# One hybrid attention, convolution and gated FFN layer over 384 tokens

A Trainium2 kernel in Tile, and a series of changes to it. Each change is traced through the code, then its result is given.

The kernel normalises 384 tokens, projects them, runs attention and a convolution branch, mixes the two, and ends with a gated FFN over column groups. Weights stream by DMA into `raw` tiles or slices of `res["raws"]`, ScalarE and VectorE split them into `hi` and `lo`, and TensorE adds three products per pair into PSUM banks. In the FFN, `step` issues at most one split per call and keeps a modelled clock `now`; `chain` and `work` place much of the remaining work in the code by that clock. The wrappers `V`, `A`, `G` and `S` chain the instructions issued through them, engine by engine, in code order, and Tile adds the waits for data and for slots. Most tags of pool `ffn` have one slot, so a tile's first write waits until the earlier tile of its tag has seen its last access.

## The inputs

The reference program's inputs, by name, type and shape:

~~~text
x_prompt: float32 [1, 256, 2048]
x_sample: float32 [8, 16, 2048]
cache_k: float32 [1, 8, 128, 8, 128]
cache_v: float32 [1, 8, 128, 8, 128]
cache_logf: float32 [1, 8, 128, 8]
state_conv: float32 [1, 8, 30, 1024]
state_ffn: float32 [1, 8, 2, 5632]
norm_mix_g: float32 [1, 2048]
w_in: float32 [1, 2048, 9224]
b_forget: float32 [1, 8]
conv_dw_w: float32 [1, 31, 1024]
conv_dw_b: float32 [1, 1024]
conv_ln_g: float32 [1, 1024]
conv_ln_b: float32 [1, 1024]
conv_pw_out: float32 [1, 1024, 2048]
q_norm_g: float32 [1, 128]
k_norm_g: float32 [1, 128]
w_att_out: float32 [1, 1024, 2048]
w_out: float32 [1, 2048, 2048]
norm_ffn_g: float32 [1, 2048]
w_up: float32 [1, 2048, 11264]
ffn_dw_w: float32 [1, 3, 5632]
ffn_dw_b: float32 [1, 5632]
w_down: float32 [1, 5632, 2048]
~~~

## The kernel

This version passes the check below. Parts that the changes do not touch are left out, as marked.

~~~python
from contextlib import ExitStack
import concourse.bass as bass
import concourse.tile as tile
from concourse import mybir
from concourse.masks import make_identity
from concourse._compat import with_exitstack
F32 = mybir.dt.float32
F32R = mybir.dt.float32r
AF = mybir.ActivationFunctionType
ALU = mybir.AluOpType
PSUM = bass.MemoryType.PSUM
ENG = mybir.EngineType
P = 128
DM = 2048
NT = 384
NTT = 3
H = 8
DC = 1024
CW = 31
DFF = 5632
EPS = 1e-6
NEG = -1e30
O_A, O_B, O_Q, O_K, O_V, O_GA, O_GB = 0, 1024, 2048, 3072, 4096, 5128, 7176
ATT_FIRST = 5
CONV_FIRST, CONV_LAG = 24, 17
LN_LAG = 0
SQ_LAG = 1
MIX_FIRST, MIX_EVERY = 2, 2
SPLIT_AHEAD, ATT_AHEAD, EVAC_AHEAD = 150, 250, 400
TURN_AHEAD = 100
R_FFN, R_DWB, R_LNG, R_LNB, R_FDB, R_QG, R_N = 0, 16, 24, 32, 40, 84, 85
WARM, FILL = 5, 2
@with_exitstack
def hybrid_step(
    ctx: ExitStack,
    tc: tile.TileContext,
    x_prompt, x_sample, cache_k, cache_v, cache_logf, state_conv, state_ffn,
    norm_mix_g, w_in, b_forget, conv_dw_w, conv_dw_b, conv_ln_g, conv_ln_b,
    conv_pw_out, q_norm_g, k_norm_g, w_att_out, w_out,
# ... lines 40 to 42 left out
):
    nc = tc.nc
    def pool(name, side="left", bufs=1, space=None):
        kw = dict(name=name, bufs=bufs, reuse_waits="tile")
        if space is not None:
            kw["space"] = space
        else:
            kw["side"] = side
        cm = tc.tile_pool(**kw)
        p = cm.__enter__()
        return p, lambda: cm.__exit__(None, None, None)
    cp, close_cp = pool("consts", side="right")
    rp, close_rp = pool("raw", side="right")
    wp, close_wp = pool("hi_lo")
    gp, close_gp = pool("acts")
    acc, close_acc = pool("acc", bufs=5, space=PSUM)
    misc, close_misc = pool("misc", bufs=3, space=PSUM)
    made = [0, 0, 2]
    banks, free = [], []
    def acc_tile():
        made[0] += 1
        return acc.tile([P, 512], F32, tag="acc", name="acc")
    def misc_tile():
        made[1] += 1
        return misc.tile([P, 512], F32, tag="misc", name="misc")
    def take():
        i = free.pop(0)
        t = banks[0].tile([P, 512], F32, tag=f"b{i}", bufs=1, name="bank")
        return i, t
    def give(b):
        free.append(b[0])
    def f(ap):
        return ap.bitcast(F32)
# ... lines 76 to 81 left out
    xs = [p_x0.tile([P, NTT, 512], F32, name=f"xs{n}") for n in range(4)]
    xin = [x_prompt[0, 0:P, :], x_prompt[0, P:2 * P, :], x_sample.rearrange("b t d -> (b t) d")]
    newest = {}
    def queued(d, chain=True):
        e = d.ins.engine
        if chain and e in newest:
            tc.add_manual_dep(d.ins, newest[e], mybir.DependencyInfo(
                mybir.DependencyClass.NoSync, mybir.DependencyReason.DATA), reason="queue")
        newest[e] = d.ins.name
    def load_x(c, n):
        cs = slice(c * P, (c + n) * P)
        o = c % 4 * P
        queued(nc.sync.dma_start(xs[c // 4][:, 0:2, o:o + n * P],
                                 x_prompt[0, :, cs].rearrange("(t p) d -> p t d", p=P)))
        queued(nc.sync.dma_start(xs[c // 4][:, 2, o:o + n * P], xin[2][:, cs]))
    ident = cp.tile([P, P], F32, name="ident")
    nc.gpsimd.memset(ident[:], 0.0)
    queued(nc.gpsimd.affine_select(out=ident[:], in_=ident[:], pattern=[[-1, P]], compare_op=ALU.not_equal, fill=1.0,
                                   base=0, channel_multiplier=1))
    def newton_rsqrt(r, s, m):
        queued(nc.scalar.activation(s, m, AF.Sqrt), in_first())
        nc.vector.reciprocal(r, s)
        tt(s, r, r, op=ALU.mult)
        tt(s, s, m, op=ALU.mult)
        ts(s, s, -0.5, 1.5, op0=ALU.mult, op1=ALU.add)
        tt(r, r, s, op=ALU.mult)
    def rsqrt(m, shape, p, tag):
        s = p.tile(shape, F32, tag=tag + "s", name=tag + "s")
        r = p.tile(shape, F32, tag=tag + "r", name=tag + "r")
        newton_rsqrt(r[:], s[:], m)
        return r
    def stream_tile():
        made[2] += bool(banks)
        i = made[2] % 6
        if i < 3:
            return rp.tile([P, 2, 512], F32, tag="raw", bufs=3, name="raw")
        return f(res["raws"][:]).rearrange("p x m t -> p (x m t)")[:, 1024 * (i - 3):1024 * (i - 2)].rearrange(
            "p (k n) -> p k n", k=2)
    def fetch_row(raw, srcs, k):
        for s in srcs:
            queued(nc.sync.dma_start(raw[:, k, :s.shape[-1]], s[:, k, :]))
    def fetch(srcs):
        raw = stream_tile()
        o = 0
        for s in srcs:
            n = s.shape[-1]
            queued(nc.sync.dma_start(raw[:, :, o:o + n], s), len(plan) >= v_last)
            o += n
        return raw, o
    def split_tiles():
        return [wp.tile([P, 2, 512], F32R, tag=tag, bufs=3, name=tag) for tag in ("hi", "lo")]
    def split_rows(hi, lo, raw, o, k):
        first = in_first()
        queued(nc.scalar.copy(hi[:, k, :o], raw[:, k, :o]), first)
        queued(tt(lo[:, k, :o], raw[:, k, :o], f(hi[:, k, :o]), op=ALU.subtract), first)
    def split(raw, o):
        hi, lo = split_tiles()
        split_rows(hi, lo, raw, o, slice(0, 2))
        return hi, lo
    plan = []
    def planned(w, k0, cols, nk, *more):
        for k in range(k0, k0 + nk, 2):
            for cl in (cols,) + more:
                plan.append([w[0, k * P:(k + 2) * P, c:c + n].rearrange("(k p) n -> p k n", p=P) for c, n in cl])
    def up_cols(g):
        return [[(512 * g, 512)], [(DFF + 512 * g, 512)]]
    V_COLS = [[(O_V + 344 * i, 344)] for i in range(3)]
    K_COLS = [[(O_K + 512 * i, 512)] for i in range(2)]
    Q_COLS = [[(O_Q + 512 * i, 512)] for i in range(2)]
    GLU_COLS = [[(O_B + 256 * g, 256), (O_A + 256 * g, 256)] for g in range(4)]
    GA_COLS = [[(O_GA + 512 * g, 512)] for g in range(4)]
    GB_COLS = [[(O_GB + 512 * g, 512)] for g in range(4)]
    N_COLS = [[(512 * g, 512)] for g in range(4)]
    FFN_PLAN = [("up", 0)]
# ... lines 156 to 158 left out
    WINO = tuple(range(1, 10))
    WINO_STEPS = [("s", 0), ("s", 1), ("b", 0), ("s", 2), ("s", 3), ("b", 2), ("c", 8), ("t", 0), ("c", 10), ("t", 1),
# ... lines 161 to 164 left out
    AO_PW = [("ao", 0), ("ao", 1), ("pw", 0), ("ao", 2), ("pw", 1), ("ao", 3), ("pw", 2), ("pw", 3)]
# ... lines 166 to 172 left out
            def two(k, cs):
                return [w_up[0, k * P:(k + 2) * P, cs].rearrange("(k p) n -> p k n", p=P)]
# ... lines 175 to 193 left out
    def in_first():
        return len(plan) >= v_last - 4
# ... lines 196 to 198 left out
    def after(units, fn):
        later.append([units, fn])
    def ahead(n):
        while plan and len(ready) < n:
            with tc.high_priority(offset=SPLIT_AHEAD):
                if x_left and (len(plan) - v_last) in range(3, 14, 2):
                    load_x(x_left.pop(0), 2)
                ready.append(operand(plan.pop(0)))
# ... lines 207 to 221 left out
    def grouped(tiles):
        def get(k):
            t = tiles[k // 4]
            return t[:, 0, k % 4, :], t[:, 1, k % 4, :]
        return get
# ... lines 227 to 234 left out
    def gemm(jobs, sides=(), wide=False):
        for js in jobs:
            js = js if isinstance(js, tuple) else (js,)
            for j in js:
                nb = 4 if j["kind"] == "A" else NTT
                if banks:
                    j["banks"] = [take() for _ in range(nb)]
                    j["ps"] = [b[1] for b in j["banks"]]
                else:
                    j["ps"] = [(misc_tile if i == 2 and (wide or j is not js[0]) else acc_tile)() for i in range(nb)]
            for j, k in [(j, k + i) for k in range(0, js[0]["nk"], 2) for j in js for i in range(2)]:
# ... lines 246 to 252 left out
                for m in range(nb):
                    s = slice(m * P, (m + 1) * P)
                    if j["kind"] == "A":
                        o = ps[m][:, :NT]
                        mm(o, hi[:, kk, s], ah, start=st, stop=False)
                        mm(o, hi[:, kk, s], al, start=False, stop=False)
# ... lines 259 to 275 left out
    def blocks(rows, put):
        src = rows.rearrange("p t (m b j) -> p b m t j", m=4, b=4)
        for b in range(4):
            for a in range(4):
                nc.vector.transpose(put(a, slice(32 * b, 32 * b + 32)), src[32 * a:32 * a + 32, b])
    def turn(rows, ft, p):
        tb = p.tile([P, 4, 4, NTT, 32], F32, tag="tb", bufs=1, name="tb")
        with tc.high_priority(offset=TURN_AHEAD):
# ... lines 284 to 286 left out
            for a in range(4):
                for q in range(4):
                    nc.sync.dma_start(ft[32 * q:32 * q + 32, a].rearrange("p m t j -> p (m t j)"),
                                      tb[32 * a:32 * a + 32, q].rearrange("p m t j -> p (m t j)"))
    def by_feature(dst):
        return lambda a, js: dst[js].rearrange("p m (t a i) -> p m t a i", t=NTT, a=4)[:, :, :, a]
    def drain(g):
        for _ in g:
            pass
    def job(kind, nk, act, evac, n=512, done=None):
        d = dict(kind=kind, nk=nk, act=act, evac=evac, n=n)
        if done is not None:
            d["done"] = done
        return d
    hT = [gp.tile([P, 2, 4, NT], F32R, tag=f"G{g}", name=f"hT{g}") for g in range(4)]
    gm = cp.tile([P, 16], F32, name="gm")
    gm_row = p_x0.tile([16, P], F32, name="gm_row")
    ssx = p_x0.tile([P, NTT, 4], F32, name="ssx")
    junk = p_x0.tile([P, 512], F32, name="junk")
# ... lines 306 to 328 left out
        def warm_up(n):
            for _ in range(n):
                mm(warm[:, :P], ident[:], ident[:], start=True, stop=True)
# ... lines 332 to 343 left out
    rs1 = cp.tile([P, NTT], F32, name="rs1")
    rs1b = cp.tile([P, NT], F32, name="rs1b")
    def diagonals(dg, r):
        for t in range(NTT):
            ts(dg[:, t, :], ident[:], r[:, t:t + 1], None, op0=ALU.mult)
        return dg
    def over_partitions(dg, dst):
        ps = misc_tile()
        for t in range(NTT):
            mm(ps[:, t * P:(t + 1) * P], ones[:], dg[:, t, :], start=True, stop=True)
        nc.scalar.copy(dst, ps[:, :NT])
    p_t, close_t = pool("attT", side="right")
    attT = p_t.tile([P, H, NT], F32, tag="T", name="attT")
    p_cv, close_cv = pool("conv", side="right")
    p_qkv, close_qkv = pool("qkv", side="right")
    vt = p_qkv.tile([P, NTT, 1032], F32, name="vt")
    kt = p_qkv.tile([P, NTT, 1024], F32, name="kt")
    qt = p_qkv.tile([P, NTT, 1024], F32, name="qt")
    vrow = p_x0.tile([P, P], F32, name="vrow")
# ... lines 363 to 366 left out
    kg = p_qkv.tile([P, P], F32, name="kg")
    queued(nc.gpsimd.dma_start(kg[:], k_norm_g[0].partition_broadcast(P)))
    bf = p_qkv.tile([P, H], F32, name="bf")
    queued(nc.gpsimd.dma_start(bf[:], b_forget[0].partition_broadcast(P)))
    ones = cp.tile([P, P], F32, name="ones")
    nc.gpsimd.memset(ones[:], 1.0)
    avg = cp.tile([P, P], F32, name="avg")
    nc.gpsimd.memset(avg[:], 1.0 / DC)
    gt = p_qkv.tile([P, P], F32, name="gt")
    nc.gpsimd.affine_select(out=gt[:], in_=ones[:], pattern=[[-1, P]], compare_op=ALU.is_ge, fill=0.0,
                            base=-1, channel_multiplier=1)
    uo = p_qkv.tile([P, 2 * P], F32, name="uo")
# ... lines 379 to 381 left out
    bm = p_qkv.tile([P, P], F32, name="bm")
# ... lines 383 to 386 left out
    mk = p_qkv.tile([P, 2, P], F32, name="mk")
# ... lines 388 to 395 left out
    col = cp.tile([P, R_N], F32, name="col")
    qgs = cp.tile([P, 1], F32, name="qgs")
    def small_columns():
        ps = misc_tile()
        tr(ps[:, :R_N], vrow[:R_N, :], ident[:R_N, :R_N])
        nc.vector.tensor_copy(col[:], ps[:, :R_N])
        ts(qgs[:], col[:, R_QG:R_QG + 1], float(P) ** -0.5, None, op0=ALU.mult)
    def first_norm():
# ... lines 404 to 422 left out
        mt = p_x0.tile([P, NTT], F32, name="mt")
# ... lines 424 to 432 left out
        dg = diagonals(p_x0.tile([P, NTT, P], F32, name="r1d"), rs1)
# ... lines 434 to 437 left out
    lg = p_qkv.tile([P, NTT, H], F32, name="lg")
    ssq = p_qkv.tile([P, 2, NTT, H], F32, name="ssq")
    def tok_job(dst, c0, n, sq):
        d = job("B", 16, ha, tok_evac(dst, c0, n))
        def post():
            for t in range(NTT):
                for h in range(c0 // P, (c0 + n) // P):
                    jk = p_qkv.tile([P, P], F32, tag="jk", bufs=2, name="jk")
                    nc.scalar.activation(jk[:], dst[:, t, h * P:(h + 1) * P], AF.Square,
                                         accum_out=ssq[:, sq, t, h:h + 1])
        d["post"] = post
        return d
    def tok_evac(dst, c0, n, shared=True):
        def ev(t, ps):
            if shared and t % 2:
                ts(dst[:, t, c0:c0 + n], ps[:, :n], rs1[:, t:t + 1], None, op0=ALU.mult)
            else:
                queued(nc.scalar.activation(dst[:, t, c0:c0 + n], ps[:, :n], AF.Identity, scale=rs1[:, t:t + 1]),
                       in_first())
        return ev
# ... lines 458 to 461 left out
    def tiny(name):
        return p_qkv.tile([P, NTT, H], F32, name=name)
# ... lines 464 to 483 left out
    lp = p_b.tile([P, 8, H], F32, name="lp")
    queued(nc.sync.dma_start(lp[:], cache_logf[0].rearrange("b p h -> p b h")))
    cwr = p_b.tile([124, 2, P], F32, name="cwr")
    queued(nc.sync.dma_start(
        cwr[:], conv_dw_w[0].rearrange("w (c p) -> (w c) p", p=P).rearrange("(i r) p -> r i p", i=2)))
    fwr = p_b.tile([66, 2, P], F32, name="fwr")
    queued(nc.sync.dma_start(
        fwr[:], ffn_dw_w[0].rearrange("w (c p) -> (w c) p", p=P).rearrange("(i r) p -> r i p", i=2)))
    cw = cp.tile([P, CW * 8], F32, name="cw")
    fw = cp.tile([P, 3 * 44], F32, name="fw")
    c_dr = p_dr.tile([H, 3 * P], F32, name="c_dr")
    d_dr = p_dr.tile([64, P], F32, name="d_dr")
    def bias_rows():
# ... lines 497 to 505 left out
        crow = p_b.tile([H, 3 * P], F32, name="crow")
# ... lines 507 to 513 left out
        drow = p_b.tile([64, P], F32, name="drow")
# ... lines 515 to 519 left out
    def head_rsqrt(a):
        ssf = ssq[:, a].rearrange("p t h -> p (t h)")
        ts(ssf, ssf, 1.0 / P, EPS, op0=ALU.mult, op1=ALU.add)
        return rsqrt(ssf, [P, NTT * H], p_qkv, f"rq{a}")[:].rearrange("p (t h) -> p t h", t=NTT)
# ... lines 524 to 531 left out
    def q_panel(n):
        blocks(qt[:, :, 512 * n:512 * (n + 1)], by_feature(attT[:, 4 * n:4 * n + 4]))
        for h in range(4 * n, 4 * n + 4):
            nc.scalar.activation(attT[:, h], attT[:, h], AF.Identity, scale=qgs[:])
    kT = qt[:].rearrange("p t n -> p (t n)").rearrange("p (h x) -> p h x", h=H)
    def k_panel(n):
        blocks(kt[:, :, 512 * n:512 * (n + 1)], by_feature(kT[:, 4 * n:4 * n + 4]))
# ... lines 539 to 554 left out
    qz = [p_att.tile([P, 4, 2, 48], F32, name=f"qz{i}") for i in range(2)]
    pz = [p_att.tile([P, 4, 2, 48], F32, name=f"pz{i}") for i in range(2)]
    for t_ in qz + pz:
        nc.gpsimd.memset(t_[:], 0.0)
    def by_stream(ap):
        return ap.rearrange("p (g r t) -> p g r t", g=4, r=2)
    def padded(t_, b):
        r = b % 2
        return t_[:, b // 2].rearrange("p r x -> p (r x)")[:, 32 * r:32 * r + 32]
    kcs, vcs, bss = {}, {}, {}
    def load_k(h):
        kc = kcs[h] = p_att.tile([P, 8 * P], F32, tag="kc", bufs=2, name="kc")
        for a in range(4):
            q = slice(32 * a, 32 * a + 32)
            nc.sync.dma_start(kc[q, :].rearrange("k (b j d) -> k b j d", b=8, j=4),
                              cache_k[0, :, :, h, q].rearrange("b (j k) d -> k b j d", j=4))
    def load_v(h):
        vc = p_att.tile([P, 8, P], F32, tag="vc", bufs=2, name="vc")
        nc.sync.dma_start(vc[:], cache_v[0, :, :, h, :].rearrange("b p d -> p b d"))
        vcs[h] = vc
    def load_b(h):
        bs = p_att.tile([P, 5 * P], F32, tag="bs", bufs=2, name="bs")
# ... lines 577 to 586 left out
    def head_past_keys(d):
        kTs = p_att.tile([P, 8, P], F32, tag="kTs", bufs=1, name="kTs")
        nc.vector.transpose(kTs[:].rearrange("p b k -> p (b k)"), kcs[d["h"]][:])
        d["kTs"] = kTs
    def head_operands(d):
        head_past_keys(d)
        d["bs"] = bss[d["h"]]
        nc.vector.tensor_copy(qz[d["h"] % 2][:, :, :, 0:16], by_stream(attT[:, d["h"], 2 * P:]))
    def head_scores(d):
# ... lines 596 to 606 left out
        pr = p_att.tile([P, 5 * P], F32, tag="pr", bufs=2, name="pr")
        mx = p_att.tile([P, 9], F32, tag="mx", bufs=2, name="mx")
# ... lines 609 to 618 left out
    def head_probs(d):
        pr = d["pr"]
        pT = p_att.tile([P, 4, P], F32, tag="pT", bufs=2, name="pT")
# ... lines 622 to 629 left out
    def head_out(d):
# ... lines 631 to 637 left out
        on = p_att.tile([P, P], F32, tag="on", bufs=2, name="on")
# ... lines 639 to 645 left out
    def head_last(d):
        ps = misc_tile()
        tr(ps[:, :P], d["on"][:], ident[:])
        nc.vector.tensor_copy(attT[:, d["h"], 2 * P:], ps[:, :P])
# ... lines 650 to 667 left out
    ut = p_cv.tile([P, 8, NT], F32, name="ut")
    sgb = [None, None]
    def glu_evac(g):
        def ev(m, ps):
            if m < 2:
                sgb[m] = p_att.tile([P, NT], F32, tag="sgb", bufs=2, name="sgb")
                tt(sgb[m][:], ps[:, :NT], rs1b[:], op=ALU.mult)
                nc.scalar.activation(sgb[m][:], sgb[m][:], AF.Sigmoid)
            else:
                u = ut[:, 2 * g + m - 2, :]
                tt(u, ps[:, :NT], rs1b[:], op=ALU.mult)
                nc.gpsimd.tensor_tensor(u, u, sgb[m - 2][:], op=ALU.mult)
        return ev
    sm = p_cv.tile([P, NT], F32, name="sm")
    sc = p_cv.tile([P, 8, 32], F32, name="sc")
    nc.gpsimd.memset(sc[:], 0.0)
    def conv():
        exts = {}
        def load_state(c):
            for a in range(4):
                o = c * P + 32 * a
                d = nc.sync.dma_start(sc[32 * a:32 * a + 30], state_conv[0, :, :, o:o + 32]
                                      .rearrange("b r d -> r b d"))
                if c == 0:
                    queued(d)
        def fill(c):
            ext = exts[c] = p_cv.tile([P, 24, 46], F32, tag="ext", bufs=2, name="ext")
# ... lines 695 to 701 left out
            su = p_cv.tile([P, 2, P], F32, tag="su", bufs=1, name="su")
# ... lines 703 to 744 left out
    aHL = [p_hl.tile([P, 2, 4, NT], F32R, name=f"aHL{i}") for i in range(2)]
    zt = [p_hl.tile([P, 2, 4, NT], F32R, name=f"zt{i}") for i in range(2)]
    p_sg, close_sg = pool("sig", side="right")
    sgA = p_sg.tile([P, NTT, DM], F32, name="sgA")
    sgB = p_sg.tile([P, NTT, DM], F32, name="sgB")
    for h in range(H):
        hi, lo = aHL[h // 4][:, 0, h % 4, :], aHL[h // 4][:, 1, h % 4, :]
        nc.scalar.copy(hi, attT[:, h, :])
        tt(lo, attT[:, h, :], f(hi), op=ALU.subtract)
    tc.keep_in_program_order(nc.gpsimd.dma_start(sample_conv[0, :, 0:14, :], state_conv[0, :, 16:30, :]))
    def cols_of(dst, t, n):
        return dst[:, t, n * 512:(n + 1) * 512]
    def sig_evac(dst, n):
        def ev(t, ps):
            nc.scalar.activation(cols_of(dst, t, n), ps[:], AF.Sigmoid, scale=rs1[:, t:t + 1])
        return ev
    def layer_norm():
        la, lb = (p_cv.tile([P, 2, NT], F32, tag="ext", bufs=2, name=f"ln{i}") for i in range(2))
        mu, r = la[:, 0, :], la[:, 1, :]
        vr = p_cv.tile([P, NTT], F32, name="vr")
        ps = misc_tile()
        mm(ps[:, :NT], avg[:], sm[:], start=True, stop=True)
        nc.scalar.copy(mu, ps[:, :NT])
        yield
        yield
# ... lines 770 to 801 left out
    def conv_branch():
        yield from conv_steps
        for _ in range(LN_LAG):
            yield
        yield from layer_norm()
    ln_steps = conv_branch()
    gemm([job("B", 16, ha, sig_evac(sg, n)) for sg in (sgA, sgB) for n in range(4)], [ln_steps], wide=True)
    def ao_evac(n):
        def ev(t, ps):
            b = cols_of(sgB, t, n)
            tt(b, ps[:], b, op=ALU.mult)
        return ev
    def ao_job(n):
        return job("B", 8, grouped(aHL), ao_evac(n))
    gemm([ao_job(n) for _, n in AO_PW[:2]], [ln_steps], wide=True)
    drain(ln_steps)
    mix = [gp.tile([P, 2, 4, NT], F32R, tag=f"G{g}", name=f"mix{g}") for g in range(4)]
    def pw_evac(n):
        def ev(t, ps):
            a = cols_of(sgA, t, n)
            tt(a, ps[:], a, op=ALU.mult)
            tt(a, a, cols_of(sgB, t, n), op=ALU.add)
        return ev
    def mix_chunk(c):
        ps = misc_tile()
        for t in range(NTT):
            tr(ps[:, t * P:(t + 1) * P], sgA[:, t, c * P:(c + 1) * P], ident[:])
        hi, lo = mix[c // 4][:, 0, c % 4, :], mix[c // 4][:, 1, c % 4, :]
        nc.scalar.copy(hi, ps[:, :NT])
        tt(lo, ps[:, :NT], f(hi), op=ALU.subtract)
    mixT = p_t.tile([P, 8, NT], F32, tag="T", name="mixT")
    def mix_panel(n):
        mT = mixT[:, 4 * (n % 2):4 * (n % 2) + 4]
        blocks(sgA[:, :, 512 * n:512 * (n + 1)], by_feature(mT))
        for m in range(4):
            hi, lo = mix[n][:, 0, m, :], mix[n][:, 1, m, :]
            nc.scalar.copy(hi, mT[:, m])
            tt(lo, mT[:, m], f(hi), op=ALU.subtract)
    def pw_done(n):
        def done():
            if n < 3:
                mix_panel(n)
            else:
                for m in range(4):
                    after(MIX_FIRST + MIX_EVERY * m, lambda c=4 * n + m: mix_chunk(c))
        return done
    gemm([ao_job(n) if what == "ao" else job("B", 8, grouped(zt), pw_evac(n), done=pw_done(n))
          for what, n in AO_PW[2:]], wide=True)
    res = {}
    def open_resid():
        close_sg()
        close_cv()
        close_t()
        close_hl()
        p_xg, res["close_xg"] = pool("xg")
        res["xg"] = [p_xg.tile([P, 2, 4, NT], F32R, name=f"xg{g}") for g in range(4)]
        res["sums"] = [p_xg.tile([P, 2, 5, 2, P], F32R, name=f"sums{n}") for n in range(2)]
        p_r, res["close_r"] = pool("resid", side="right")
        res["y"] = y = p_r.tile([P, NTT, DM], F32, name="y")
        res["rs2"] = p_r.tile([P, NTT], F32, name="rs2")
        res["ss2"] = p_r.tile([P, NTT, 4], F32, name="ss2")
        res["f"], res["close_f"] = pool("ffn", side="right")
        for n in range(4):
            cs = slice(n * 512, (n + 1) * 512)
            nc.sync.dma_start(y[:, 0:2, cs], x_prompt[0, :, cs].rearrange("(t p) d -> p t d", p=P))
            nc.sync.dma_start(y[:, 2, cs], xin[2][:, cs])
    after(MIX_FIRST + 3 * MIX_EVERY + 1, open_resid)
    def wo_evac(n):
        def ev(t, ps):
            ys = cols_of(res["y"], t, n)
            tt(ys, ps[:], ys, op=ALU.add)
            jk = res["f"].tile([P, 4, 4, NTT, 32], F32, tag="tb", bufs=1, name="jk2")
            nc.scalar.activation(jk[:].rearrange("p a b c d -> p (a b c d)")[:, 0:512], ys, AF.Square,
                                 accum_out=res["ss2"][:, t, n:n + 1])
        return ev
    def norm_panel(n):
        xg = res["xg"][n]
        yT = res["f"].tile([P, 4, NT], F32, tag="uT", bufs=1, name="yT")
        blocks(res["y"][:, :, 512 * n:512 * (n + 1)], by_feature(yT))
        for m in range(4):
            nc.scalar.activation(yT[:, m], yT[:, m], AF.Identity, scale=col[:, R_FFN + 4 * n + m:R_FFN + 4 * n + m + 1])
        nc.scalar.copy(xg[:, 0], yT[:])
        tt(xg[:, 1], yT[:], f(xg[:, 0]), op=ALU.subtract)
        if n < KP // 2:
            x = yT[:].rearrange("p (k c) (t i) -> p k c t i", c=2, t=NTT)
            tm = row_tile("ur")[:].rearrange("p t n -> p (t n)")[:, 0:10 * P].rearrange("p (s k i) -> p s k i", s=5, k=2)
            tt(tm[:, 0], x[:, :, 0, 1], x[:, :, 1, 1], op=ALU.add)
            tt(tm[:, 1], tm[:, 0], x[:, :, 0, 0], op=ALU.subtract)
            tt(tm[:, 2], x[:, :, 0, 1], x[:, :, 0, 0], op=ALU.subtract)
            tt(tm[:, 3], x[:, :, 1, 0], tm[:, 1], op=ALU.subtract)
            tt(tm[:, 4], x[:, :, 0, 2], x[:, :, 1, 2], op=ALU.add)
            sums = res["sums"][n]
            nc.scalar.copy(sums[:, 0], tm)
            tt(sums[:, 1], tm, f(sums[:, 0]), op=ALU.subtract)
        else:
            if "diff" not in res:
                res["diff"] = row_tile("gr")
            df = diff_rows(n)
            tt(df, yT[:, :, 0:P], yT[:, :, P:2 * P], op=ALU.subtract)
    KP = 4
    def row_tile(tag):
        return res["f"].tile([P, NTT, 512], F32, tag=tag, bufs=1, name=tag)
    def diff_rows(n):
        o = 4 * P * (n - KP // 2)
        return res["diff"][:].rearrange("p t n -> p (t n)")[:, o:o + 4 * P].rearrange("p (m i) -> p m i", m=4)
    def diff_of(n, part):
        d = res["dHL"][:, part].rearrange("p m x -> p (m x)")
        o = 4 * P * (n - KP // 2)
        return d[:, o:o + 4 * P].rearrange("p (m i) -> p m i", m=4)
    def split_diff(n):
        nc.scalar.copy(diff_of(n, 0), diff_rows(n))
        tt(diff_of(n, 1), diff_rows(n), f(diff_of(n, 0)), op=ALU.subtract)
    def wo_done(n):
        def done():
            if n == 3:
                res["dHL"] = gp.tile([P, 2, 4, NT], F32R, tag="G3", name="dHL")
# ... lines 918 to 924 left out
    def second_norm():
        p_f, ss2, rs2 = res["f"], res["ss2"], res["rs2"]
        m2 = p_f.tile([P, NTT], F32, name="m2")
        nc.vector.tensor_reduce(m2[:], ss2[:], axis=mybir.AxisListType.X, op=ALU.add)
        ts(m2[:], m2[:], 1.0 / DM, EPS, op0=ALU.mult, op1=ALU.add)
        r2 = rsqrt(m2[:], [P, NTT], p_f, "r2")
        nc.vector.tensor_copy(rs2[:], r2[:])
    gemm([job("B", 16, grouped(mix), wo_evac(n), done=wo_done(n)) for n in range(4)], wide=True)
    last = [(made[0] - 2) % 5, (made[0] - 1) % 5, 5 + (made[1] - 1) % 3]
    close_misc()
    close_acc()
    bank_pool, close_banks = pool("banks", space=PSUM)
    free += [i for i in range(8) if i not in last] + last
    banks.append(bank_pool)
    res["raws"] = gp.tile([P, 2, 4, NT], F32R, tag="G2", name="raws")
    p_f, y, xg, rs2, close_f, close_r = (res[k] for k in ("f", "y", "xg", "rs2", "close_f", "close_r"))
    class InOrder:
        def __init__(self, engine):
            self.engine = engine
        def __getattr__(self, name):
            op = getattr(self.engine, name)
            def call(*args, **kw):
                d = op(*args, **kw)
                queued(d)
                return d
            return call
    V, A, G, S = (InOrder(e) for e in (nc.vector, nc.scalar, nc.gpsimd, nc.sync))
    MM, HI, LO, SUM, RAWS, MOVES, SLACK = 0.227, 1.05, 1.22, 0.7, 6, 7.5, 0.8
    sfT = p_f.tile([P, 44, 16], F32, name="sfT")
    def old_states(tag):
        return row_tile(tag)[:].rearrange("p t n -> p (t n)")[:, 0:44 * 32].rearrange("p (c i) -> p c i", i=32)
    sfr, sfw = old_states("gr"), old_states("ur")
    nc.gpsimd.memset(sfr, 0.0)
    for a in range(4):
        nc.gpsimd.dma_start(sfr[32 * a:32 * a + 16],
                            state_ffn[0].rearrange("b r (c a d) -> a (b r) c d", a=4, d=32)[a])
    extf = p_f.tile([P, 4, 24, 18], F32, name="extf")
    for m in range(4):
        nc.gpsimd.memset(extf[:, m, 0, 0:2], 0.0)
    acts = {}
    now = {"PE": 0.0, "DVE": 0.0, "ACT": 0.0, "POOL": 0.0, "SP": 0.0}
    todo = {"DVE": [], "ACT": []}
    def issue(eng, cost, fn, ready=0.0):
        now[eng] = max(now[eng], ready) + cost
        fn()
        return now[eng]
    def chain(ready, items):
        if not items:
            return
        first, rest = items[0], items[1:]
        if isinstance(first, list):
            for branch in first:
                chain(ready, branch)
            return chain(ready, rest)
        eng, cost, lag, fn = first
        if eng in todo:
            todo[eng].append((ready, cost, lag, fn, rest))
        else:
            chain(issue(eng, cost, fn, ready) + lag, rest)
    def work(eng, until):
        while True:
            for n, (ready, cost, lag, fn, rest) in enumerate(todo[eng]):
                if max(ready, now[eng]) + cost <= until:
                    break
            else:
                return
            todo[eng].pop(n)
            end = issue(eng, cost, fn, ready)
            chain(end + lag, rest)
    staged, pending = [], []
    room = [RAWS]
    def raw_tile():
        room[0] -= 1
        return stream_tile()
    def load(dst, srcs):
        for x in srcs:
            S.dma_start(dst[:, :, :], x)
    def load_ahead():
        while plan:
            e = plan[0]
            if isinstance(e, list):
                if room[0] < 1:
                    return
                raw = raw_tile()
                load(raw, e)
                staged.append((None, raw))
            elif e[0] == "U":
                if room[0] < 2:
                    return
                ru, rg = raw_tile(), raw_tile()
                load(ru, e[2])
                load(rg, e[1])
                staged.append(("U", ru, rg))
            else:
                staged.append(("G", staged[-1][2], staged[-1][1]))
            plan.pop(0)
    def combine(e):
        if e[0] == "U":
# ... lines 1023 to 1025 left out
            V.tensor_tensor(ru[:, 1, :], ru[:, 1, :], rg[:, 0, :], op=ALU.subtract)
            now["DVE"] += 3 * SUM
        elif e[0] == "G":
            _, rg, ru = e
            V.tensor_tensor(rg[:, 1, :], rg[:, 1, :], ru[:, 1, :], op=ALU.subtract)
            now["DVE"] += SUM
    fins = []
    def step(mults, products):
        t = now["PE"]
        for e in ("ACT", "DVE"):
            now[e] = max(now[e], t)
        end = t + MM * mults
        load_ahead()
        nxt = staged.pop(0) if staged else None
        high = SPLIT_AHEAD if t < 60 else 0
        if nxt:
            hi, lo = split_tiles()
            with tc.high_priority(offset=high):
                A.copy(hi[:], nxt[1][:])
            now["ACT"] += HI
            hi_done = now["ACT"]
        for eng, cost, fn in fins:
            with tc.high_priority(offset=high):
# ... lines 1049 to 1055 left out
        if nxt:
            work("DVE", hi_done + 0.1)
            now["DVE"] = max(now["DVE"], hi_done) + LO
            with tc.high_priority(offset=high):
                V.tensor_tensor(lo[:], nxt[1][:], f(hi[:]), op=ALU.subtract)
            ready.append((hi, lo))
            room[0] += 1
        with tc.high_priority(offset=high):
            load_ahead()
        for e in ("ACT", "DVE", "ACT"):
            work(e, end + SLACK)
        now["PE"] = end
    class Turn:
        def __init__(self, tiles, rows):
            self.tiles, self.rows = tiles, rows
        def one(self, t):
            if t == 0:
                self.tb = p_f.tile([P, 4, 4, NTT, 32], F32, tag="tb", bufs=1, name="tb")
            V.transpose(self.tb[:].rearrange("p q m t j -> p t m q j")[:, t],
                        getattr(self.tiles, self.rows)[:, t, :].rearrange("p (m q j) -> p m q j", m=4, q=4))
        def move(self):
            self.ft = p_f.tile([P, 4, 4, NTT, 32], F32, tag="uT", bufs=1, name="uT")
            for a in range(4):
                for q in range(4):
                    (G if q % 2 else S).dma_start(self.ft[32 * q:32 * q + 32, a].rearrange("p m t j -> p (m t j)"),
                                                  self.tb[32 * a:32 * a + 32, q].rearrange("p m t j -> p (m t j)"))
        def blocks(self):
            return [("DVE", 0.72, 0.2, lambda t=t: self.one(t)) for t in range(NTT)]
        def moves(self):
            return [("POOL", MOVES, 2.5, self.move)]
    def states_out(g, gr):
        cs = slice(512 * g, 512 * (g + 1))
        G.dma_start(prompt_ffn[0, 0, :, cs], gr[P - 2:P, 1, :])
        for r in range(2):
            G.dma_start(sample_ffn[0, :, r, cs], gr[14 + r:P:16, 2, :])
    def joined(n, items):
        left = [n]
        def one():
            left[0] -= 1
            if left[0] == 0:
                chain(now["NONE"], items)
            now["NONE"] = 0.0
        return [("NONE", 0.0, 0.0, one)]
    def finish_up(g, tiles, ready, both=True):
        gt, ut = Turn(tiles, "gr"), Turn(tiles, "ur")
        def ext_copy(a):
            A.copy(extf[:, :, :, 2:18].rearrange("p m (t a h) s -> p a (m t) h s", t=NTT, a=4)[:, a],
                   gt.ft[:, a].rearrange("p m t (h s) -> p (m t) h s", h=2))
        def halo():
            G.tensor_copy(extf[:, :, 1:16, 0:2], extf[:, :, 0:15, 16:18])
            G.tensor_copy(extf[:, :, 16:24, 0:2], sfT[:, 4 * g:4 * g + 4, :].rearrange("p m (b r) -> p m b r", r=2))
        def tap(w, m):
            c = 4 * g + m
            o = tiles.sg[:, m].rearrange("p (a t) -> p a t", t=16)
            v = extf[:, m, :, w:w + 16]
            wc = fw[:, w * 44 + c:w * 44 + c + 1]
# ... lines 1112 to 1115 left out
        def halves(x):
            return x.rearrange("p m (t a j) -> p a (m t) j", t=NTT, a=4)
        def ft(h):
            return ut.ft[:, 2 * h:2 * h + 2].rearrange("p a m t j -> p a (m t) j")
        def part(k, h):
            return halves(tiles.act[:, k])[:, 2 * h:2 * h + 2]
        def mul(h):
            V.tensor_tensor(ft(h), ft(h), halves(tiles.sg[:])[:, 2 * h:2 * h + 2], op=ALU.mult)
        copies = [("ACT", 0.5, 0.2, lambda a=a: ext_copy(a)) for a in range(4)]
        conv = [("POOL", 1.4, 0.3, halo)]
        conv += [("DVE", 0.5 if w == 0 else 0.64, 0.1, lambda w=w, m=m: tap(w, m)) for w in range(3) for m in range(4)]
        conv += [("ACT", 0.85, 0.2, lambda h=h: A.activation(tiles.sg[:, 2 * h:2 * h + 2], tiles.sg[:, 2 * h:2 * h + 2],
                                                            AF.Silu)) for h in range(2)]
        out = [("POOL", 2.7, 0.0, lambda: states_out(g, tiles.gr))]
        end = [[[("DVE", 0.97, 0.2, lambda h=h: mul(h)), ("ACT", 0.83, 0.2, lambda h=h: A.copy(part(0, h), ft(h))),
                 ("DVE", 0.97, 0.2, lambda h=h: V.tensor_tensor(part(1, h), ft(h), f(part(0, h)), op=ALU.subtract))]
                for h in range(2)]]
        last = joined(2, end)
        move_u = joined(2, ut.moves() + last)
        gate = gt.blocks() + gt.moves() + [[copies + [[move_u, conv + last]], ut.blocks() + move_u if both else [], out]]
        if both:
            chain(ready, gate)
            return None
        chain(ready, gate)
        return lambda ready: chain(ready, ut.blocks() + move_u)
    now["NONE"] = 0.0
    class Tiles:
        def __init__(self, g):
            self.g = g
        def __getattr__(self, name):
            if name == "sg":
                t = p_f.tile([P, 4, NT], F32, tag="sg", bufs=1, name="sg")
            elif name == "act":
                t = acts[self.g] = gp.tile([P, 2, 4, NT], F32R, tag=f"G{self.g % 2}", name=f"act{self.g}")
            else:
                t = row_tile(name)
            setattr(self, name, t)
            return t
    def three(o, ah, al, h, l, kk, start, stop, **kw):
        mm(o, ah, h[:, kk, :], start=start, stop=False, **kw)
        mm(o, ah, l[:, kk, :], start=False, stop=False, **kw)
        mm(o, al, h[:, kk, :], start=False, stop=stop, **kw)
    def wino(g):
        def tok(c, t):
            return tuple(xg[c // 4][:, i, c % 4, t * P:(t + 1) * P] for i in range(2))
        def summed(n, kp):
            return tuple(res["sums"][kp // 2][:, i, n, kp % 2, :] for i in range(2))
        def differ(c):
            return tuple(diff_of(c // 4, i)[:, c % 4, :] for i in range(2))
# ... lines 1165 to 1185 left out
        def rows_from(b, rows, t):
            return ("ACT", 0.68, lambda: A.activation(getattr(tiles, rows)[:, t, :], ps[b][1][:], AF.Identity,
                                                      scale=rs2[:, t:t + 1]))
        def rows_plus(b, rows, t, base):
            return ("DVE", 0.68, lambda: V.scalar_tensor_tensor(
                getattr(tiles, rows)[:, t, :], ps[b][1][:], rs2[:, t:t + 1], getattr(tiles, base)[:, t, :],
                op0=ALU.mult, op1=ALU.add))
        for j, halves in enumerate(steps):
# ... lines 1194 to 1203 left out
            if j == last_s[0]:
                fins.append(rows_from(1, "gr", 0))
            done = [b for b in ("g", 3, 2, 7, "u", 1, 5, 4) if uses[b][-1][0] == j]
            for b in done:
                gr, ur = "gr", "ur"
                fins.extend({"g": lambda: [rows_from("g", gr, 2)], "u": lambda: [rows_from("u", ur, 2)],
                         3: lambda: [rows_from(3, ur, 0)], 2: lambda: [rows_plus(2, gr, 0, gr)],
                         7: lambda: [rows_from(7, ur, 1)], 1: lambda: [rows_plus(1, ur, 1, ur), rows_plus(1, ur, 0, ur)],
                         5: lambda: [rows_plus(5, ur, 0, ur)],
                         4: lambda: [rows_plus(4, gr, 1, ur), rows_plus(5, ur, 1, ur)]}[b]())
                for x in ((4, 5) if b == 4 else () if b == 5 else (b,)):
                    fins.append(("NONE", 0.0, lambda x=x: give(ps[x])))
            if j == len(steps) - 1:
                fins.append(("NONE", 0.0, lambda: finish_up(g, tiles, now["DVE"] + 0.3)))
    def tokens(js):
        bs = [[] for _ in js]
        nk = js[0][1]
        for k in range(0, nk, 2):
            for j, (act, _, evac, then) in enumerate(js):
                def products(h, l):
                    bs[j] = bs[j] or [take() for _ in range(NTT)]
                    for kk in range(2):
                        ah, al = act(k + kk)
                        for t in range(NTT):
                            s = slice(t * P, (t + 1) * P)
                            three(bs[j][t][1][:], ah[:, s], al[:, s], h, l, kk, k + kk == 0, k + kk == nk - 1)
                step(18, products)
                if k == nk - 2:
                    for t in range(NTT):
                        fins.append(evac(t, bs[j][t][1]))
                        fins.append(("NONE", 0.0, lambda b=bs[j][t]: give(b)))
                    fins.append(("NONE", 0.0, lambda then=then: then()))
    def up_rows(tiles, rows):
        return lambda t, ps: ("ACT", 0.68, lambda: A.activation(getattr(tiles, rows)[:, t, :], ps[:], AF.Identity, scale=rs2[:, t:t + 1]))
    def plain_up(g):
        tiles, then = Tiles(g), []
        tokens([(grouped(xg), 16, up_rows(tiles, "gr"), lambda: then.append(finish_up(g, tiles, now["ACT"] + 0.3, False)))])
        tokens([(grouped(xg), 16, up_rows(tiles, "ur"), lambda: then[0](now["ACT"] + 0.3))])
    def down(gs):
        def tiles(k):
            t = acts[gs[k // 4]]
            return t[:, 0, k % 4, :], t[:, 1, k % 4, :]
        def add(n):
            def ev(t, ps):
                def fn():
                    ys = y[:, t, n * 512:(n + 1) * 512]
                    V.tensor_tensor(ys, ps[:], ys, op=ALU.add)
                    if gs[-1] == 10:
                        dst = [y_prompt[0, 0:P], y_prompt[0, P:2 * P], y_sample.rearrange("b t d -> (b t) d")][t]
                        S.dma_start(dst[:, n * 512:(n + 1) * 512], ys)
                return ("DVE", 0.68, fn)
            return ev
        js = [(tiles, 4 * len(gs), add(n), lambda: None) for n in range(4)]
        for j in js:
            tokens([j])
    def turn_states():
        V.transpose(sfw, sfr)
        G.tensor_copy(sfT[:], sfw[:, :, 0:16])
    chain(25.0, [("DVE", 1.7, 0.0, turn_states)])
    for what, g in FFN_PLAN:
        if what == "down":
            down(g)
        elif g in WINO:
            wino(g)
        else:
            plain_up(g)
    for _, _, fn in fins:
        fn()
    assert not plan and not ready and not any(todo.values())
    pe_order.__exit__(None, None, None)
    close_f()
    close_r()
    res["close_xg"]()
    close_banks()
    close_gp()
# ... lines 1279 to 1282 left out
_INS = ["x_prompt", "x_sample", "cache_k", "cache_v", "cache_logf", "state_conv", "state_ffn",
# ... lines 1284 to 1286 left out
_OUTS = [((1, 256, 2048), "float32"), ((8, 16, 2048), "float32"),
# ... lines 1288 to 1291 left out
def kernel(**inputs):
# ... lines 1293 to 1299 left out
    for name in _INS:
        a = _np.ascontiguousarray(inputs[name])
        arrays[f"in_{name}_dram"] = a
        args.append(nc.dram_tensor(f"in_{name}_dram", a.shape, _mybir.dt.from_np(a.dtype), kind="ExternalInput").ap())
    for i, (shape, dtype) in enumerate(_OUTS):
        dt = _mybir.dt.from_np(_np.dtype(dtype))
        args.append(nc.dram_tensor(f"out_{i}_dram", shape, dt, kind="ExternalOutput").ap())
# ... lines 1307 to 1311 left out
~~~

## The check

Each version is built for the chip and then run in the instruction-level simulator with its race detector on. The run must end, and the outputs must be finite and agree with the reference within bounds. A version can fail by a data race (a PSUM bank conflict among them), a semaphore race, a deadlock, NaN or inf, wrong values, a read of memory that it has not written, or a refusal by the build. The simulator fills memory that was never written with NaN and refuses most reads of bytes that still belong to an earlier tile. Tile gives a tile its slot at its first write; tiles of one tag take their slots in the order in which the code first writes them, while other ready work may be reordered; a deadlock over slots is found when the kernel is built.

## Change 1, to the kernel above

~~~diff
--- before.py
+++ after.py
@@ -57,7 +57,7 @@
     gp, close_gp = pool("acts")
     acc, close_acc = pool("acc", bufs=5, space=PSUM)
     misc, close_misc = pool("misc", bufs=3, space=PSUM)
-    made = [0, 0, 2]
+    made = [0, 0, -1]
     banks, free = [], []
     def acc_tile():
         made[0] += 1
@@ -112,7 +112,7 @@
         return r
     def stream_tile():
         made[2] += bool(banks)
-        i = made[2] % 6
+        i = made[2] % 6 if banks else 0
         if i < 3:
             return rp.tile([P, 2, 512], F32, tag="raw", bufs=3, name="raw")
         return f(res["raws"][:]).rearrange("p x m t -> p (x m t)")[:, 1024 * (i - 3):1024 * (i - 2)].rearrange(
@@ -865,6 +865,12 @@
             cs = slice(n * 512, (n + 1) * 512)
             nc.sync.dma_start(y[:, 0:2, cs], x_prompt[0, :, cs].rearrange("(t p) d -> p t d", p=P))
             nc.sync.dma_start(y[:, 2, cs], xin[2][:, cs])
+        sfr = res["f"].tile([P, 4, NT], F32, tag="sg", bufs=1, name="sfr")
+        sfr = res["sfr"] = sfr[:].rearrange("p m t -> p (m t)")[:, 0:44 * 32].rearrange("p (c i) -> p c i", i=32)
+        nc.gpsimd.memset(sfr, 0.0)
+        for a in range(4):
+            nc.gpsimd.dma_start(sfr[32 * a:32 * a + 16],
+                                state_ffn[0].rearrange("b r (c a d) -> a (b r) c d", a=4, d=32)[a])
     after(MIX_FIRST + 3 * MIX_EVERY + 1, open_resid)
     def wo_evac(n):
         def ev(t, ps):
@@ -950,14 +956,8 @@
             return call
     V, A, G, S = (InOrder(e) for e in (nc.vector, nc.scalar, nc.gpsimd, nc.sync))
     MM, HI, LO, SUM, RAWS, MOVES, SLACK = 0.227, 1.05, 1.22, 0.7, 6, 7.5, 0.8
+    newest.clear()
     sfT = p_f.tile([P, 44, 16], F32, name="sfT")
-    def old_states(tag):
-        return row_tile(tag)[:].rearrange("p t n -> p (t n)")[:, 0:44 * 32].rearrange("p (c i) -> p c i", i=32)
-    sfr, sfw = old_states("gr"), old_states("ur")
-    nc.gpsimd.memset(sfr, 0.0)
-    for a in range(4):
-        nc.gpsimd.dma_start(sfr[32 * a:32 * a + 16],
-                            state_ffn[0].rearrange("b r (c a d) -> a (b r) c d", a=4, d=32)[a])
     extf = p_f.tile([P, 4, 24, 18], F32, name="extf")
     for m in range(4):
         nc.gpsimd.memset(extf[:, m, 0, 0:2], 0.0)
@@ -1257,9 +1257,10 @@
         for j in js:
             tokens([j])
     def turn_states():
-        V.transpose(sfw, sfr)
-        G.tensor_copy(sfT[:], sfw[:, :, 0:16])
-    chain(25.0, [("DVE", 1.7, 0.0, turn_states)])
+        w = row_tile("ur")[:].rearrange("p t n -> p (t n)")[:, 0:44 * 32].rearrange("p (c i) -> p c i", i=32)
+        V.transpose(w, res["sfr"])
+        G.tensor_copy(sfT[:], w[:, :, 0:16])
+    chain(20.0, [("DVE", 1.7, 0.0, turn_states)])
     for what, g in FFN_PLAN:
         if what == "down":
             down(g)
~~~

The change starts the FFN's stream tiles in the `raw` slots, fills `sfr` in `open_resid` under tag `sg`, clears `newest`, and runs `turn_states` at 20.0 with its own `ur` tile. Two things are to be checked: whether `turn_states` reads `res["sfr"]` before `tiles.sg` is first written, and whether each tile `stream_tile` returns is free of earlier readers when `load` writes it.

`open_resid` fills `sfr` in the one `sg` slot by `nc.gpsimd.memset(sfr, 0.0)` and four DMAs. A step of `plain_up` lasts 18 × 0.227 = 4.086, and `work` issues `turn_states` once `until` reaches 20.0 + 1.7 = 21.7. `end + SLACK` is 21.23 in the fifth step and 25.32 in the sixth, so `V.transpose(w, res["sfr"])` is issued in the sixth. `tap` uses `tiles.sg` only behind `gt.moves()`, and the gate rows are not written before the ninth step. The `sg` wait therefore points back to earlier code.

`made[2]` is 0 at the first FFN call, so calls 0 to 2 take `raw` tiles and calls 3 to 5 take the three disjoint 1024-column slices of `res["raws"]`. `room` starts at 6, regains one after the subtract of each split, and `staged` is first in, first out. Load n + 6 thus follows split n in the code, and Tile makes it wait for those readers. `newest.clear()` only removes edges, so no circle forms.

Verdict: it passes the check.

Result: the version passed the check.

## Change 2, on top of change 1

~~~diff
--- before.py
+++ after.py
@@ -956,8 +956,14 @@
             return call
     V, A, G, S = (InOrder(e) for e in (nc.vector, nc.scalar, nc.gpsimd, nc.sync))
     MM, HI, LO, SUM, RAWS, MOVES, SLACK = 0.227, 1.05, 1.22, 0.7, 6, 7.5, 0.8
-    newest.clear()
     sfT = p_f.tile([P, 44, 16], F32, name="sfT")
+    def old_states(tag):
+        return row_tile(tag)[:].rearrange("p t n -> p (t n)")[:, 0:44 * 32].rearrange("p (c i) -> p c i", i=32)
+    sfr, sfw = old_states("gr"), old_states("ur")
+    nc.gpsimd.memset(sfr, 0.0)
+    for a in range(4):
+        nc.gpsimd.dma_start(sfr[32 * a:32 * a + 16],
+                            state_ffn[0].rearrange("b r (c a d) -> a (b r) c d", a=4, d=32)[a])
     extf = p_f.tile([P, 4, 24, 18], F32, name="extf")
     for m in range(4):
         nc.gpsimd.memset(extf[:, m, 0, 0:2], 0.0)
@@ -998,7 +1004,7 @@
         return stream_tile()
     def load(dst, srcs):
         for x in srcs:
-            S.dma_start(dst[:, :, :], x)
+            (nc.sync if now["PE"] < 20 else S).dma_start(dst[:, :, :], x)
     def load_ahead():
         while plan:
             e = plan[0]
~~~

The change restores `old_states` with the fill of `sfr` in tag `gr`, drops `newest.clear()`, and issues loads through plain `nc.sync` while `now["PE"]` is below 20. Two things are to be checked: whether loads outside the `S` order still reach their slots before the splits that read them, and whether the restored `gr` and `ur` tiles leave those slots available to `tiles.gr` and `turn_states`.

`now["PE"] = end` is set last in `step`, so the first five steps, starting at 0 to 16.34, load through plain `nc.sync`. On the page "DMA: Bandwidth & Descriptors" the Trainium skill says that a shared queue does not order the data of two DMAs; only the completion semaphore does. Each `A.copy(hi[:], nxt[1][:])` reads the tile its load wrote, and Tile makes it wait for that load with or without the `S` chain. `room` lets load n + 6 be issued only after split n, so its slot wait points back to earlier code.

`sfr` in tag `gr` has five writers, the memset and four DMAs on plain `nc.gpsimd`, and no reader. Its slot is released when those end, all issued before the first FFN step, while `tiles.gr` is first written in the ninth. `sfw` is never written and takes no slot. `turn_states` needs `until` of 21.7, which the sixth step supplies with 25.32; its `w` takes the `ur` slot, and `tiles.ur` follows in the seventeenth step. Both slots are available.

Verdict: it passes the check.

Result: the version passed the check.

## Change 3, to the kernel above

~~~diff
--- before.py
+++ after.py
@@ -57,7 +57,7 @@
     gp, close_gp = pool("acts")
     acc, close_acc = pool("acc", bufs=5, space=PSUM)
     misc, close_misc = pool("misc", bufs=3, space=PSUM)
-    made = [0, 0, 2]
+    made = [0, 0, -1]
     banks, free = [], []
     def acc_tile():
         made[0] += 1
@@ -112,7 +112,7 @@
         return r
     def stream_tile():
         made[2] += bool(banks)
-        i = made[2] % 6
+        i = made[2] % 6 if banks else 0
         if i < 3:
             return rp.tile([P, 2, 512], F32, tag="raw", bufs=3, name="raw")
         return f(res["raws"][:]).rearrange("p x m t -> p (x m t)")[:, 1024 * (i - 3):1024 * (i - 2)].rearrange(
@@ -950,6 +950,7 @@
             return call
     V, A, G, S = (InOrder(e) for e in (nc.vector, nc.scalar, nc.gpsimd, nc.sync))
     MM, HI, LO, SUM, RAWS, MOVES, SLACK = 0.227, 1.05, 1.22, 0.7, 6, 7.5, 0.8
+    newest.clear()
     sfT = p_f.tile([P, 44, 16], F32, name="sfT")
     def old_states(tag):
         return row_tile(tag)[:].rearrange("p t n -> p (t n)")[:, 0:44 * 32].rearrange("p (c i) -> p c i", i=32)
@@ -998,7 +999,7 @@
         return stream_tile()
     def load(dst, srcs):
         for x in srcs:
-            S.dma_start(dst[:, :, :], x)
+            (nc.sync if now["PE"] < 20 else S).dma_start(dst[:, :, :], x)
     def load_ahead():
         while plan:
             e = plan[0]
@@ -1259,7 +1260,7 @@
     def turn_states():
         V.transpose(sfw, sfr)
         G.tensor_copy(sfT[:], sfw[:, :, 0:16])
-    chain(25.0, [("DVE", 1.7, 0.0, turn_states)])
+    chain(41.0, [("DVE", 1.7, 0.0, turn_states)])
     for what, g in FFN_PLAN:
         if what == "down":
             down(g)
~~~

The change starts the stream tiles in the `raw` slots, clears `newest`, issues loads through plain `nc.sync` while `now["PE"]` is below 20, and delays `turn_states` to 41.0. Two things are to be checked: whether loads outside the `S` order get their slots without a circular wait, and whether `sfr` is transposed before `tiles.gr` takes the `gr` slot.

Calls 0 to 2 of `stream_tile` in the FFN take `raw` tiles and calls 3 to 5 take slices of `res["raws"]`. `room` starts at 6 and regains one after each split, so load n + 6 comes after split n in the code. Its wait is for earlier work, and plain `nc.sync` and `newest.clear()` only take edges away. The loads form no circle.

`sfr` occupies the single `gr` slot until `V.transpose(sfw, sfr)`. Steps of `plain_up` last 4.086; eight of them end at 32.69, and the ninth issues the `A.activation` that first writes `tiles.gr`. `turn_states` needs `until` of 42.7, but `end + SLACK` is 41.66 in the tenth step, so the transpose is issued in the eleventh.

The activation waits for the transpose to free the slot. The tenth step's `A.copy(hi[:], nxt[1][:])` is chained behind the activation, the tenth step's subtract on `V` needs that `hi`, and the transpose is chained behind the subtract. Each member waits for the next, and the build finds the deadlock.

Verdict: it deadlocks.

Result: the version deadlocked.

~~~text
DeadlockException: Deadlock detected!
Tile gr_7902 (needed by I-7903, InstActivation from kernel.py::947) is waiting for a slot of tag 'gr' (without tag= or offset=, a tile's tag is its name) of pool 'ffn' (bufs=1); all of that tag's slots are held by gr_7686.
If the tiles on a line above must be live at the same time, raise bufs= for their tag or give some of them another tag.
  line 1308, in kernel: with _tile.TileContext(nc) as tc:
~~~

## Change 4, on top of change 2

~~~diff
--- before.py
+++ after.py
@@ -956,6 +956,7 @@
             return call
     V, A, G, S = (InOrder(e) for e in (nc.vector, nc.scalar, nc.gpsimd, nc.sync))
     MM, HI, LO, SUM, RAWS, MOVES, SLACK = 0.227, 1.05, 1.22, 0.7, 6, 7.5, 0.8
+    newest.clear()
     sfT = p_f.tile([P, 44, 16], F32, name="sfT")
     def old_states(tag):
         return row_tile(tag)[:].rearrange("p t n -> p (t n)")[:, 0:44 * 32].rearrange("p (c i) -> p c i", i=32)
@@ -1263,10 +1264,9 @@
         for j in js:
             tokens([j])
     def turn_states():
-        w = row_tile("ur")[:].rearrange("p t n -> p (t n)")[:, 0:44 * 32].rearrange("p (c i) -> p c i", i=32)
-        V.transpose(w, res["sfr"])
-        G.tensor_copy(sfT[:], w[:, :, 0:16])
-    chain(20.0, [("DVE", 1.7, 0.0, turn_states)])
+        V.transpose(sfw, sfr)
+        G.tensor_copy(sfT[:], sfw[:, :, 0:16])
+    chain(41.0, [("DVE", 1.7, 0.0, turn_states)])
     for what, g in FFN_PLAN:
         if what == "down":
             down(g)
~~~

The change restores `newest.clear()` and makes `turn_states` transpose the `sfr` held in tag `gr` into `sfw`, at 41.0 instead of 20.0. Two things are to be checked: whether that transpose is issued before `tiles.gr` is first written, and whether the `sg` tile still filled in `open_resid`, now without a reader, gives up its slot before `tiles.sg` is written.

`turn_states` now reads the `sfr` of `old_states("gr")`, which is filled before the first FFN step and holds the only `gr` slot until `V.transpose(sfw, sfr)`. At 41.0 the transpose needs `until` of 42.7. A step of `plain_up` advances the clock by 4.086, so `end + SLACK` reaches 41.66 in the tenth step and 45.75 in the eleventh. The first write of `tiles.gr` comes earlier, in the ninth, from the activation in `up_rows`.

That activation waits for the slot and stops `A`: the tenth step's `A.copy(hi[:], nxt[1][:])` is chained behind it. The tenth step's `V.tensor_tensor(lo[:], nxt[1][:], f(hi[:]), op=ALU.subtract)` waits for that `hi`. The transpose is chained behind this subtract on `V`, so the slot is never released and the circle is closed.

The `sg` tile of `open_resid` has a memset and four DMAs as its only accesses. All are earlier in the code than `tap`, so its slot comes free. The deadlock is over `gr` alone.

Verdict: it deadlocks.

Result: the version deadlocked.

~~~text
DeadlockException: Deadlock detected!
Tile gr_7908 (needed by I-7909, InstActivation from kernel.py::953) is waiting for a slot of tag 'gr' (without tag= or offset=, a tile's tag is its name) of pool 'ffn' (bufs=1); all of that tag's slots are held by gr_7692.
If the tiles on a line above must be live at the same time, raise bufs= for their tag or give some of them another tag.
  line 1314, in kernel: with _tile.TileContext(nc) as tc:
~~~
